# A change to a kernel

A Trainium2 kernel in Tile. Each change is traced through the code before it is run; then its result is given, and at the end why.

## The inputs

From the reference program:

~~~python
D_MODEL = 1024
BATCH = 1
SEQ = 512
DEPTH = 2
DEC_BATCH = 1
DEC_SEQ = 256
PAST_LEN = 128
HEAD_DIM = 64
A_WIDTH = D_MODEL // 2
A_HEADS = A_WIDTH // HEAD_DIM
B_WIDTH = D_MODEL - A_WIDTH
IN_AB = 3 * A_WIDTH + 3 * B_WIDTH
DILATED_BRANCHES = ((128, 1), (512, 4), (2048, 16))
CONV_WIDTH = 3
ROPE_THETA = 500000.0
ROPE_DIM = HEAD_DIM // 4
RWKV_HEAD = 64
RWKV_HEADS = D_MODEL // RWKV_HEAD
DECAY_LORA = 64
AAA_LORA = 64
GATE_LORA = 128
GN_EPS = 64e-5
N_MEM = 256
CA_HEADS = 4
CA_HEAD_DIM = D_MODEL // CA_HEADS
FF_RAW = -(-8 * D_MODEL // 3)
D_FF = -(-FF_RAW // 256) * 256
N_EVEN = (DEPTH + 1) // 2
N_ODD = DEPTH // 2
RMS_EPS = 1e-6
NEG_INF = -1e30
kernel_name = 'hybrid_dilated_conv_rwkv7_encoder'
~~~

The reference program's inputs, by name, type and shape:

~~~text
x_prompt: float32 [1, 512, 1024]
x_sample: float32 [1, 256, 1024]
mem_prompt: float32 [1, 256, 1024]
mem_sample: float32 [1, 256, 1024]
norm_mix: float32 [2, 1024]
norm_cross: float32 [2, 1024]
norm_mem: float32 [2, 1024]
norm_ffn: float32 [2, 1024]
norm_final: float32 [1024]
ab_w_in: float32 [1, 1024, 3072]
ab_w_out: float32 [1, 1024, 1024]
ab_conv: float32 [1, 3, 512]
rw_mu: float32 [1, 6, 1024]
rw_wr: float32 [1, 1024, 1024]
rw_wk: float32 [1, 1024, 1024]
rw_wv: float32 [1, 1024, 1024]
rw_wo: float32 [1, 1024, 1024]
rw_w0: float32 [1, 2, 1024]
rw_w1: float32 [1, 2, 1024, 64]
rw_w2: float32 [1, 2, 64, 1024]
rw_a0: float32 [1, 2, 1024]
rw_a1: float32 [1, 2, 1024, 64]
rw_a2: float32 [1, 2, 64, 1024]
rw_g1: float32 [1, 1024, 128]
rw_g2: float32 [1, 128, 1024]
rw_kk: float32 [1, 1024]
rw_ka: float32 [1, 1024]
rw_rk: float32 [1, 16, 64]
rw_lnx_w: float32 [1, 1024]
rw_lnx_b: float32 [1, 1024]
ca_wq: float32 [2, 1024, 1024]
ca_wkv: float32 [2, 1024, 2048]
ca_wo: float32 [2, 1024, 1024]
ffn_wgu: float32 [2, 1024, 5632]
ffn_wdown: float32 [2, 2816, 1024]
~~~

## The kernel

This version passes the check below. Parts that the changes do not touch are left out, as marked.

~~~python
import copy
import itertools
from contextlib import ExitStack, contextmanager
import concourse.bass as bass
import concourse.tile as tile
from concourse import mybir
from concourse.masks import make_identity
F32 = mybir.dt.float32
F32R = mybir.dt.float32r
I32 = mybir.dt.int32
AF = mybir.ActivationFunctionType
OP = mybir.AluOpType
AX = mybir.AxisListType
PSUM = bass.MemoryType.PSUM
D = 1024
KT = 8
SP, SS = 512, 256
T = SP + SS
SEQS = ((0, SP), (SP, T))
# ... lines 20 to 28 left out
class Net:
# ... lines 30 to 35 left out
        self.W, self.seqs = T, SEQS
        self.slots, self.wide = None, False
# ... lines 38 to 40 left out
    def big(self, name):
        pool, n = self.bigs
        tag, n = ("t", n) if self.slots else ("i", self.small) if name in ("xi", "kvr", "e", "tab") else ("t", n)
        return pool.tile([128, self.W], F32, name=name, tag=tag, bufs=n)
    def at(self, n):
        f = copy.copy(self)
        f.W, f.seqs = n, ((0, n),)
        return f
# ... lines 49 to 54 left out
    def open_x(self, side="right"):
        self.res = self.tc.tile_pool(name="res", bufs=1, side=side, reuse_waits="tile")
# ... lines 57 to 59 left out
    def save_x(self, to, q):
        s0, s1 = SEQS[q]
        for m in range(KT):
            self.nc.sync.dma_start(to[q][m], self.x[m][:, s0:s1])
    def of(self, q):
        s0, s1 = SEQS[q]
# ... lines 66 to 68 left out
    def normed_of(self, q):
        s0, s1 = SEQS[q]
# ... lines 71 to 75 left out
    def open_dense(self, small=3):
        self.dn = ExitStack()
        pool = lambda name, bufs=1, **kw: self.dn.enter_context(self.tc.tile_pool(name=name, bufs=bufs, reuse_waits="tile", **kw))
        self.wp = pool("wp", 2)
        self.xsp = pool("xsp")
        self.nrm = pool("nrm")
        self.bigs, self.small = (pool("bigs"), NBIG), small
        self.open_psum()
    def open_psum(self):
        self.pd = ExitStack()
        pool = lambda name, bufs: self.pd.enter_context(self.tc.tile_pool(name=name, bufs=bufs, space=PSUM, reuse_waits="tile"))
# ... lines 87 to 92 left out
    def phase(self, name="ph"):
        with self.tc.tile_pool(name=name, bufs=1, reuse_waits="tile") as p:
# ... lines 95 to 97 left out
    def consts(self):
        nc, a = self.nc, self.a
        self.ident = self.cst.tile([128, 128], F32, name="ident")
# ... lines 101 to 113 left out
    def p(self, name, i, m):
        c = self.col[name] + i * 8 + m
        return self.par[:, c:c + 1]
# ... lines 117 to 144 left out
    def square(self, m, x, acc=None, quick=False):
        nc = self.nc
        if m == 0:
            acc = self.nrm.tile([128, self.W], F32, name="acc", bufs=1)
            nc.scalar.activation(acc, x, AF.Square)
        else:
            sq = self.big("sq")
# ... lines 152 to 156 left out
    def rstd(self, acc, spread=True):
        nc, n = self.nc, self.W // 128
        ps = self.sm(8)
        acc = acc if type(acc) is tuple else (acc,)
# ... lines 161 to 175 left out
        return self.slots.tile([128, 514], F32, name="f" + n, bufs=8)
    def split(self, src, g=None, tag="xs", bufs=16):
        nc = self.nc
        hi, lo = self.pair(tag, bufs)
        if g is None:
            nc.scalar.copy(hi, src)
            nc.vector.tensor_sub(lo, src, hi.bitcast(F32))
        else:
            nc.scalar.activation(hi, src, AF.Copy, scale=g)
            nc.vector.scalar_tensor_tensor(lo, src, g, hi.bitcast(F32), op0=OP.mult, op1=OP.subtract)
        return hi, lo
    def norm_in(self, name, l):
        out, ps = [], None
# ... lines 189 to 196 left out
    def wcols(self, w, r0, nk, c0, n, keep=None):
# ... lines 198 to 203 left out
        W = min(n, 2048 // nk // 128 * 128 if nk > 1 else 512)
        cw = min(W, 1024 // max(2, nk) // 128 * 128)
        for g0 in range(c0, c0 + n, W):
            g = min(W, c0 + n - g0)
            raw = self.wp.tile([128, nk, W], F32, name="wraw", bufs=2)
            nc.sync.dma_start(raw[:, :, :g], w[r0:r0 + nk * 128, g0:g0 + g].rearrange("(k p) c -> p k c", p=128))
            for j in range(0, g, cw):
                m = min(cw, g - j)
                parts = []
                for k0 in range(0, nk, -(-nk // 2)):
                    k1 = min(nk, k0 - (-nk // 2))
                    hi = self.wp.tile([128, k1 - k0, cw], F32R, name="whi", bufs=4)
                    lo = self.wp.tile([128, k1 - k0, cw], F32R, name="wlo", bufs=4)
# ... lines 217 to 219 left out
                for i in range(0, m, 128):
                    if keep:
                        low = self.kept((*keep, (g0 + j + i) // 128), nk)
# ... lines 223 to 225 left out
    def wtiles(self, seq):
        nc = self.nc
        pool = self.slots or self.ph
        def load():
            for parts, nk, *scale in seq:
                for k0 in range(0, nk, 4):
                    n = min(4, nk - k0)
                    raw = (self.slot("a")[:, :512].rearrange("p (k c) -> p k c", c=128) if self.wide else
                           pool.tile([128, 4, 128], F32, name="traw", bufs=2))
# ... lines 235 to 242 left out
                    hi = pool.tile([128, 4, 128], F32R, name="thi", bufs=3)
                    lo = pool.tile([128, 4, 128], F32R, name="tlo", bufs=3)
# ... lines 245 to 257 left out
        ps = [self.pmm.tile([128, self.W], F32, name="mm") for _ in ws]
# ... lines 259 to 262 left out
    def mm(self, ps, w, xs, start=True, stop=True):
        for _ in self.mms(ps, w, xs, start, stop):
# ... lines 265 to 269 left out
    def mms(self, ps, w, xs, start=True, stop=True):
        nc = self.nc
        n = len(xs) if type(xs) is list else KT
        for k in range(n):
            xh, xl = xs[k] if type(xs) is list else next(xs)
# ... lines 275 to 281 left out
    def ffn(self, l, given=None, groups=((0, 8), (8, 16), (16, 22)), keep=None, outs=None):
# ... lines 283 to 285 left out
        low = ("gu",) if given else None
# ... lines 287 to 290 left out
        else:
            xs, acc = self.norm_in("norm_ffn", l)
# ... lines 293 to 329 left out
    def ffn_down(self, l, h0, hid, low=None):
# ... lines 331 to 335 left out
    def ffn_small(self, l, x, hid, part, h):
# ... lines 337 to 339 left out
        xs, acc = self.norm_in("norm_ffn", l)
# ... lines 341 to 353 left out
        for h0 in range(h, NH, 4):
            h1 = min(h0 + 4, NH)
            for j in range(h0, h1):
# ... lines 357 to 369 left out
                hi, lo = hid[j - h0]
# ... lines 371 to 378 left out
    def mem_norm(self):
        nc, acc = self.nc, None
        src = [self.a["mem"][128 * m:128 * m + 128] for m in range(KT)]
        for m in range(KT):
            t = self.big("mst")
            nc.sync.dma_start(t, src[m])
            acc = self.square(m, t, acc)
# ... lines 386 to 395 left out
    def mem_kv(self, l):
        nc, a = self.nc, self.a
        kvd = self.kvd[l]
        hl = []
        for m in range(KT):
            t = self.slots.tile([128, 512], F32, name="traw", bufs=2) if self.slots else self.big("mst")
# ... lines 402 to 418 left out
    def ca(self, l, kv):
        nc, a = self.nc, self.a
        KV = {}
        def load(h):
            for m in (2 * h, 2 * h + 1):
                for i, n in ((m, "K"), (KT + m, "V")):
                    t = self.at(512).big("kvr")
                    nc.sync.dma_start(t, self.kvd[l][i])
                    hl = [kv.tile([128, 512], F32R, name=n + s, bufs=2 if n == "K" else 3) for s in "hl"]
# ... lines 428 to 431 left out
        xs, acc = self.norm_in("norm_cross", l)
# ... lines 433 to 444 left out
        def attend(h, st):
            q = st["q"]
            pT = [self.ph.tile([128, 2, T], F32R, name="pT" + s, bufs=1) for s in "hl"]
            def turn(p, t2):
# ... lines 449 to 452 left out
                hi, lo = cut(pT, slice(None), slice(t2 * 256, t2 * 256 + 256))
# ... lines 454 to 507 left out
    def mixer0_tables(self, pool):
# ... lines 509 to 513 left out
        ts = [self.at(512).big("tab") for _ in range(3)]
# ... lines 515 to 532 left out
    def mixer0(self):
# ... lines 534 to 537 left out
        ps = None
# ... lines 539 to 560 left out
        def proj(col, scale=1.0):
# ... lines 562 to 583 left out
        def keys(p, o):
            z = rotary(proj(512 + p * 128))
            hi = [self.ph.tile([128, T], F32R, name="qk", bufs=12) for _ in heads]
            lo = [self.ph.tile([128, T], F32R, name="qk", bufs=12) for _ in heads]
# ... lines 588 to 602 left out
        def turned(o):
            v = o["v"]
            V = o["V"] = [self.ph.tile([128, 6, 128], F32R, name="V" + s, bufs=1) for s in "hl"]
            for h in range(2):
# ... lines 607 to 609 left out
                hi, lo = cut(V, slice(3 * h, 3 * h + 3))
                nc.scalar.copy(hi, ps)
                nc.vector.tensor_sub(lo, ps, hi.bitcast(F32))
        def attend(p, o):
            q, k = o["q"], o["k"]
            py = self.pmm.tile([128, T], F32, name="py", bufs=1)
            def turn(e, pT, hs, s0, t, n):
# ... lines 617 to 619 left out
                hi, lo = cut(pT, slice(0, n // 128), slice(t % 2 * 128, t % 2 * 128 + 128))
# ... lines 621 to 656 left out
        def conv(p, o):
# ... lines 658 to 664 left out
            for s0, s1 in SEQS:
                for j, x, y in ((0, 0, 1), (2, 1, 0)):
                    to = h[:, s0 + y:s1 - x]
# ... lines 668 to 671 left out
        def out(p, o):
            wa = self.wcols(w_out, p * 128, 1, 0, D)
# ... lines 674 to 682 left out
        part = lambda f, p: f(p, st[p])
# ... lines 684 to 689 left out
        weave((part(keys, 0), 2))
        weave((part(values, 0), 1))
# ... lines 692 to 695 left out
        weave((attends(), 52), (itertools.chain(*dense), 70), (mem_norm, 32, 12))
        weave((part(out, 3), 4))
# ... lines 698 to 700 left out
    def mixer1_tables(self, c):
        nc = self.nc
        self.tri = c.tile([128, 2, 128], F32, name="tri2")
        with self.tc.tile_pool(name="tri", bufs=1) as t:
# ... lines 705 to 707 left out
            for d in range(2):
                for r in range(2):
                    for q in range(2):
                        strict = q == d
                        nc.vector.tensor_scalar(tri[64 * r:64 * r + 64, d, 64 * q:64 * q + 64],
                                                v[64 * r:64 * r + 64, 64 * q:64 * q + 64],
                                                float(64 * (q - r) + strict), None, op0=OP.is_ge)
            nc.vector.tensor_copy(self.tri[:, 0, :], tri[:, 0, :])
            nc.vector.tensor_copy(self.tri[:, 1, 64:128], tri[:, 1, 64:128])
            nc.vector.tensor_copy(self.tri[:, 1, 0:64][:, ::-1], tri[:, 1, 0:64])
        self.gmu = c.tile([128, 2, 48], F32, name="gmu")
# ... lines 719 to 728 stand in the diff
        self.lane = c.tile([128, 2], F32, name="lanes")
        nc.vector.tensor_reduce(self.lane[:, 0:1], self.id32[:, 0:16], axis=AX.X, op=OP.add)
        nc.vector.tensor_reduce(self.lane[:, 1:2], self.id32[:, 16:32], axis=AX.X, op=OP.add)
        self.head0 = c.tile([128, 8, 64], mybir.dt.bfloat16, name="head0")
        nc.vector.memset(self.head0, 1.0)
# ... lines 734 to 736 left out
        nc.vector.tensor_scalar(self.ka[:, 0, :], self.par[:, k0:k0 + 8], 0.5, None, op0=OP.mult)
        nc.vector.tensor_scalar(self.ka[:, 1, :], self.par[:, k0:k0 + 8], -0.5, 1.0, op0=OP.mult, op1=OP.add)
        self.half = c.tile([128, 4, 8], F32, name="half")
        for i, nm in enumerate(("rw_w0", "rw_a0")):
            k0 = self.col[nm]
            nc.vector.tensor_scalar(self.half[:, 2 * i:2 * i + 2, :].rearrange("p a b -> p (a b)"),
                                    self.par[:, k0:k0 + 16], 0.5, None, op0=OP.mult)
    def rwkv_in(self, x, save, L):
# ... lines 745 to 753 left out
        def shift(m):
# ... lines 755 to 758 left out
            else:
                z = self.ph.tile([128, n + 2], F32, name=f"xn{m}")
# ... lines 761 to 763 left out
            nc.vector.scalar_tensor_tensor(z[:, 1:n + 1], s, self.p("norm_mix", 1, m), rstd, op0=OP.mult, op1=OP.mult)
            nc.gpsimd.tensor_add(x[m], z[:, 0:n], z[:, 2:n + 2])
        def mixed(i, tag="xs", bufs=16):
            for m in range(KT):
                if not xn[m]:
                    shift(m)
                t = self.big("xi")
                nc.scalar.activation(t, xn[m][:, 1:n + 1], AF.Copy, scale=self.mu[:, 0, 8 * i + m:8 * i + m + 1])
                nc.vector.scalar_tensor_tensor(t, x[m], self.mu[:, 1, 8 * i + m:8 * i + m + 1], t, op0=OP.mult, op1=OP.add)
                yield self.split(t, tag=tag, bufs=bufs)
        if self.slots:
            nxt, r = [], []
            for _ in self.small_low(x, L, mixed(FULL[0][1]), r, nxt):
# ... lines 777 to 779 left out
            return
        lora = self.wtiles([([w[0], w[1]] if len(w.shape) == 3 else [w], KT)
                            for w in (a[w][0] for w in ("rw_g1", "rw_w1", "rw_a1"))])
        def low(i):
            ps = self.pmm.tile([128, n], F32, name="mm")
# ... lines 785 to 791 stand in the diff
            ps = [(self.pmm.tile([128, n], F32, name="mm"), wc) for wc in itertools.islice(wcs, 3)]
            xs = []
            for m, xm in enumerate(mixed(i)):
                xs.append(xm)
                for t, wc in ps:
                    for _ in self.mms(t, wc[m:m + 1], [xm], m == 0, m == KT - 1):
                        pass
                yield
            for m in range(KT):
# ... lines 801 to 805 left out
                z = self.big("pt")
                nc.scalar.copy(z, t)
                nc.sync.dma_start(save[c, m], z)
                yield
        lows = itertools.chain(*[low(i) for i in LOW])
        fulls = [full(c, i) for c, i in FULL]
        p = -(-8 // PIECE[n])
        for _ in take(fulls[0], KT + 3):
            pass
        for _ in take(lows, p):
            pass
        weave((fulls[0], 3 + 5 * p), (lows, 2 * p))
        for g in fulls[1:]:
            yield from g
    def low_end(self, i, to, ps):
        nc = self.nc
        if LOW[i] == "a":
            nc.scalar.copy(to, ps)
        else:
            nc.scalar.activation(to, ps, AF.Tanh, scale=0.5 if LOW[i] == "g" else 1.0)
        if LOW[i] == "g":
            nc.vector.tensor_scalar(to, to, 0.5, 0.5, op0=OP.mult, op1=OP.add)
    def small_low(self, x, L, mix, rstd, nxt):
        nc, n = self.nc, PIECE[self.W]
        xs, sq = [], None
        for m in range(KT):
            xs.append(self.split(x[m]))
            sq = self.square(m, x[m], sq, True)
        yield
        w1 = [self.a[f"rw_{LOW[i]}1"][0] for i in LOW]
        w1 = [[w[0], w[1]] if len(w.shape) == 3 else [w] for w in w1]
        ws = self.wtiles([([p[512 * r:512 * r + 512] for p in w], 4, self.gmu[:, h, KT * i + 4 * r:KT * i + 4 * r + 4])
                          for i, w in zip(LOW, w1) for r in range(2) for h in range(2)])
        for j, i in enumerate(LOW):
            if j == len(LOW) - 1:
                t = self.big("x")
                nc.gpsimd.tensor_copy(t, x[KT - 1])
                x[KT - 1] = t
            ps = [self.pmm.tile([128, self.W], F32, name="mm") for _ in range(2)]
            for r in range(0, KT, 4):
                wr = [[next(ws) for _ in range(4)] for _ in ps]
                for k in range(0, 4, n):
                    for t, w4 in zip(ps, wr):
                        for q in range(k, k + n):
                            self.mm(t, w4[q:q + 1], xs[r + q:r + q + 1], r + q == 0, r + q == KT - 1)
# ... lines 851 to 857 stand in the diff
                rstd.append(self.rstd(sq))
                yield
            nc.gpsimd.tensor_mul(b, b, rstd[0])
            nc.gpsimd.tensor_mul(t, t, rstd[0])
# ... lines 862 to 867 stand in the diff
        for j, (c, i) in enumerate(FULL):
            xs, nxt = nxt, []
            it = mixed(FULL[j + 1][1]) if j + 1 < len(FULL) else iter(())
            w = a["rw_w" + c][0]
# ... lines 872 to 874 left out
            def out(m, ps):
                z = self.big("pt")
                nc.scalar.copy(z, ps)
# ... lines 878 to 883 left out
            pss = [self.pmm.tile([128, self.W], F32, name="mm") for _ in last]
            for r in range(0, KT, 4):
                wr = [[next(ws) for _ in range(4)] for _ in last]
                for k in range(0, 4, n):
                    for m, ps, w4 in zip(last, pss, wr):
                        for q in range(k, k + n):
                            for _ in self.mms(ps, w4[q:q + 1], xs[r + q:r + q + 1], r + q == 0, r + q == KT - 1):
# ... lines 891 to 896 left out
    def rwkv_out(self, z, x):
        nc = self.nc
        zs = []
        for s in z:
            t = self.big("zt")
            nc.sync.dma_start(t, s)
            zs.append(self.split(t))
        yield
        for m, w in enumerate(self.wcols(self.a["rw_wo"][0], 0, 8, 0, D)):
            ps = self.pmm.tile([128, self.W], F32, name="mm")
            yield from self.mms(ps, w, zs)
            t = self.big("xt")
# ... lines 909 to 912 left out
    def rwkv_out_part(self, k0, zs, x):
        for m, w in enumerate(self.wcols(self.a["rw_wo"][0], 128 * k0, len(zs), 0, D)):
            ps = self.pmm.tile([128, self.W], F32, name="mm")
            for _ in self.mms(ps, w, zs):
                pass
            self.nc.vector.tensor_add(x[m], x[m], ps)
    def head_rsqrt(self, sq, eps, scale, clamp, big, pool):
# ... lines 920 to 926 stand in the diff
        if clamp is None:
            nc.vector.tensor_scalar(w[:, :8], f, scale, eps, op0=OP.mult, op1=OP.add)
        else:
            nc.vector.tensor_scalar(w[:, :8], f, clamp, None, op0=OP.max)
        y = self.rsqrt_of(w, 8)
        bc = big("bc2").rearrange("p (t h c) -> p t h c", t=4, h=2)
        nc.scalar.copy(bc, y[:, :8].rearrange("p (t h) -> p t h", h=2).unsqueeze(3).to_broadcast([128, 4, 2, 64]))
        out = pool.tile([128, 512], F32, name="e")
# ... lines 935 to 941 stand in the diff
        units = [(0, [(p, slice(0, 512))]) for p in range(8)]
        units += [(1, [(p, slice(0, 256)), (p + 1, slice(256, 512))]) for p in range(0, 8, 2)]
        last, tc = [None], self.tc
        steps = ([(s, s, 0, s, 7 - s) for s in range(8)],
                 [(4 * c + s, 4 - 4 * c + s, c, s, 3 - s) for s in range(4) for c in range(2)])
        NG = 4
        t6 = lambda name: ph.tile([128, 8 * 65], F32, name=name, tag="t", bufs=6)[:, :W]
        tt = lambda name: self.tl.tile([128, W], F32, name=name, tag="tt", bufs=3)
        c8 = lambda t: t.rearrange("p (c t) -> p c t", c=NC_)
        flat = lambda t: t.rearrange("p a t -> p (a t)")
        lohi = [slice(0, 64), slice(64, 128)]
        quart = lambda d, i: slice(64 * d + 32 * i, 64 * d + 32 * i + 32)
        rc = lambda c: slice(W - c.stop, W - c.start)
        X_ = [ph.tile([128, 16, 128], F32, name=f"Xinv{i}") for i in range(2)]
        XL = ph.tile([128, 16, 32], F32, name="XL0")
        for X in X_:
            nc.vector.memset(X, 0.0)
        S_ = [ph.tile([128, 2, 128], F32, name=f"S{i}") for i in range(4)]
        for S in S_:
            nc.vector.memset(S, 0.0)
# ... lines 962 to 983 stand in the diff
            sq = t6("kksq")
            nc.scalar.activation(sq, kk, AF.Square)
            yield
            AR = []
            BK = []
# ... lines 989 to 999 stand in the diff
                return th
            for d in range(2):
                rv = (lambda t: t[:, ::-1]) if d else (lambda t: t)
                sg = second(0, d)
                nc.scalar.activation(sg, sg, AF.Copy, scale=0.5, bias=0.5)
                cu = t6("cu")
                nc.vector.tensor_tensor_scan(cu, self.head0.rearrange("p c t -> p (c t)"), sg, 0.0, OP.mult, OP.add)
                yield
                E = ph.tile([128, NC_ * 65], F32, name="E", tag="t", bufs=6).rearrange("p (c t) -> p c t", c=NC_)
                nc.gpsimd.memset(E[:, :, 0:1], 1.0)
                nc.scalar.activation(E[:, :, 1:65], c8(cu), AF.Exp, scale=-KAPPA)
                Ei = cu
                nc.scalar.activation(Ei, cu, AF.Exp, scale=KAPPA)
                nc.gpsimd.tensor_copy(dec[:, 8 * d:8 * d + 8], E[:, :, 64])
                if d == 0:
                    nkk = kk
                    rn = self.head_rsqrt(sq, 0.0, 1.0, 1e-24, t6, self.pp)
                    nc.vector.scalar_tensor_tensor(nkk, kk, -1.0, rn, op0=OP.mult, op1=OP.mult)
                yield
                bk = ph.tile([128, NC_, 2, 64], F32, name=f"bk{d}", bufs=3 - d)
                ar = ph.tile([128, NC_, 2, 64], F32, name=f"ar{d}", bufs=3 - d)
                AR.append(ar)
                nc.gpsimd.tensor_mul(ar[:, :, d, :], c8(rv(nkk)), E[:, :, 0:64])
                to = ar[:, :, 1 - d, :]
                nc.gpsimd.tensor_mul(to[:, :, ::-1] if d else to, c8(rv(r)), E[:, :, 1:65])
                th = second(1, d)
                yield
                ka = t6("kka")
                nc.vector.scalar_tensor_tensor(ka, th, 1.0, rv(nkk), op0=OP.add, op1=OP.mult)
                nc.vector.scalar_tensor_tensor(bk[:, :, d, :], c8(ka), -0.5, c8(Ei), op0=OP.mult, op1=OP.mult)
                for p, c in parts:
                    to = th[:, rc(c) if d else c]
                    nc.scalar.activation(to, to, AF.Identity, scale=self.ka[:, 0, p:p + 1], bias=self.ka[:, 1, p:p + 1])
                yield
                nc.gpsimd.tensor_mul(th, th, rv(k))
                nc.vector.tensor_mul(bk[:, :, 1 - d, :], c8(th), c8(Ei))
                if d == 0:
                    ks = th
                else:
                    nc.gpsimd.tensor_add(ks, ks, th[:, ::-1])
# ... lines 1040 to 1052 stand in the diff
            o["G"] = []
            AR, BK = o["AR"], o["BK"]
            o["X"] = X_[u % 2]
            st = steps[units[u][0]]
            for i in range(NG):
                gt = ph.tile([128, 2, 2, 2, 128], F32, name="G", bufs=7)
                ps = [self.pg.tile([128, 2, 2, 128], F32, name=f"g{h}") for h in range(2)]
                for j in range(2):
                    for d in range(2):
                        c = st[2 * i + j][d]
                        for h in range(2):
                            nc.tensor.matmul(ps[h][:, j, d, :], lhsT=flat(BK[d][lohi[h], c]), rhs=flat(AR[d][lohi[h], c]),
# ... lines 1065 to 1067 left out
                o["G"].append(gt)
                for q in range(4):
                    d, f = q // 2, (q % 2) * 32
                    qs = slice(32 * q, 32 * q + 32)
                    nc.scalar.copy(XL[qs, 4 * i:4 * i + 4, :].rearrange("p (s h) i -> p s h i", h=2),
# ... lines 1073 to 1077 left out
            xt = ph.tile([128, 16, 32], F32, name="lane", tag="Y", bufs=1)
            nc.vector.transpose(xt.rearrange("p m (a s) -> p m a s", a=2), XL.rearrange("p u (a m) -> p m a u", a=2))
            xr = ph.tile([128, 32, 16], F32, name="xr", tag="xr", bufs=1)[:, :16]
            nc.vector.scalar_tensor_tensor(xr, xt[:, :, 0:16], self.lane[:, 0:1], xt[:, :, 16:32], op0=OP.mult, op1=OP.add)
# ... lines 1082 to 1115 left out
        def merge(u, o):
# ... lines 1117 to 1139 left out
            for d in range(2):
                nc.scalar.copy(X[quart(d, 0), :, quart(d, 1)], ps[quart(d, 0)])
            yield
        def scan(u, o):
            q, parts = units[u]
            st = steps[q]
            AR, BK, dec, G, X = o["AR"], o["BK"], o["dec"], o["G"], o["X"]
            v2 = ph.tile([128, NC_, 2, 64], F32, name="v2", bufs=1)
            for p, c in parts:
                b = slice(c.start // 64, c.stop // 64)
                v = v2[:, b, 1, :]
                nc.sync.dma_start(v, rkv[q]["v", p].rearrange("p (c t) -> p c t", t=64))
                nc.scalar.copy(v2[:, b, 0, :], v[:, ::-1, ::-1])
            y = o["y"] = tt("y")
            todo = [0]
            def pour():
                todo[0] += rate[2 + u] / 24
                while todo[0] >= 1:
                    todo[0] -= 1
                    with tc.issue_after(last[0].ins):
                        next(fill, None)
            def mm(o, lhsT, rhs, start=False):
                last[0] = nc.tensor.matmul(o, lhsT=lhsT, rhs=rhs, start=start, stop=False, skip_group_check=True)
            def ahead(i):
                g = st[2 * i:2 * i + 2]
                uv = ph.tile([128, 2, 2, 128], F32, name="uv", bufs=2)
                ps = self.pe.tile([128, 2, 128], F32, name="e")
# ... lines 1167 to 1173 stand in the diff
                    for d in range(2):
                        nc.tensor.transpose(ps[:, j, d, :], flat(BK[d][:, s[d]]), self.ident)
                nc.scalar.copy(bt, ps)
                return uv, bt
            state, left = {}, {}
# ... lines 1179 to 1182 left out
            for i in range(NG):
                uv, bt = nxt
                for j in range(2):
                    s0, s1, ch, before, after = st[2 * i + j]
                    cd = (s0, s1)
# ... lines 1188 to 1190 left out
                    for h in range(2):
                        for d in range(2):
                            mm(P[lohi[d], lohi[h]], G[i][:, j, h, d, lohi[d]], uv[:, j, d, lohi[h]], h == 0)
                    if before:
                        for d in range(2):
                            mm(P[lohi[d]], AR[d][:, cd[d], d, :], S0[:, d, :])
                    pour()
                    R = ph.tile([128, 128], F32, name="R", bufs=1)
                    nc.scalar.copy(R, P)
                    for h in range(2):
                        mm(U[:, lohi[h]], X[:, 4 * i + 2 * j + h, :], R[:, lohi[h]])
                    nc.scalar.copy(uv[lohi[0], j, 0, :], U[lohi[0]])
# ... lines 1203 to 1205 left out
                    if after:
                        for d in range(2):
                            for h in range(2):
                                mm(Z[lohi[h], d, :], bt[:, j, d, lohi[h]], uv[:, j, d, lohi[h]])
                        S1 = S_[2 * ch + before % 2]
                        for h in range(2):
                            to = S1[lohi[h], :, lohi[h]]
                            if before:
                                nc.vector.tensor_add(to, Z[lohi[h]], left[ch][lohi[h]])
                            else:
                                nc.vector.tensor_copy(to, Z[lohi[h]])
                    ycols = [slice(64 * n, 64 * n + 64) for n in (s0, 7 - s1)]
                    for d in range(2):
                        for h in range(2):
                            mm(ybank[lohi[h], ycols[d]], uv[:, j, d, lohi[h]], G[i][:, j, h, d, lohi[1 - d]], fresh[h])
# ... lines 1221 to 1224 left out
                    if after:
                        state[ch] = S1
                        if after > 1:
                            left[ch] = ph.tile([128, 2, 64], F32, name="Sd", bufs=2)
                            c, w = s0 + 1, 8 + s1 - s0
                            for h in range(2):
                                nc.gpsimd.tensor_mul(left[ch][lohi[h]], S1[lohi[h], :, lohi[h]],
                                                     dec[lohi[h], c:c + w + 1:w].unsqueeze(2).to_broadcast([64, 2, 64]))
                    if j == 0 and i + 1 < NG:
                        nxt = ahead(i + 1)
                    pour()
                    yield
            nc.scalar.copy(y, ybank)
# ... lines 1238 to 1249 stand in the diff
            nc.vector.tensor_mul(y, y, self.head_rsqrt(sq, 64e-5, 1.0 / 64, None, tt, self.pp))
            for p, c in parts:
# ... lines 1252 to 1259 stand in the diff
                if u < NU - 1:
                    nc.sync.dma_start(zs[q][p], z)
            yield
        NU = len(units)
        st = [{} for _ in range(NU)]
        part = lambda f, u: f(u, st[u]) if 0 <= u < NU else iter(())
        more = lambda n: (take(fill, int(n + .5)), n + 1)
        rate = [n * r / sum(f) for n, f in zip(self.fill_len(), FILL) for r in f]
# ... lines 1268 to 1274 stand in the diff
        for n in "krv":
            t = ph.tile([128, W], F32, name="io" + n, bufs=1)
            for c in (slice(0, SS), slice(SS, 2 * SS)):
                nc.sync.dma_start(t[:, c], zs[1][len(z)])
                z.append(t[:, c])
# ... lines 1280 to 1285 left out
    def fill(self, l, f, xsave, rkv, L, zs):
        nc = self.nc
        hid = [f.slot("a").bitcast(F32R) for j in range(4)]
        hid = [(t[:, 0:256], t[:, 256:512]) for t in hid]
        x = [t[:, 256 * j:256 * j + 256] for t in [f.slot("a") for m in range(KT // 2)] for j in range(2)]
        for m in range(KT):
            nc.sync.dma_start(x[m], xsave[1][m])
        yield from f.ffn_small(0, x, hid, self.xpart, EARLY)
        for m in range(KT):
            nc.sync.dma_start(xsave[1][m], x[m])
        yield
        yield from f.rwkv_in(x, rkv[1], L[1])
        f = f.at(512)
        yield from f.mem_kv(l)
        yield from f.rwkv_out([zs[0][m] for m in range(KT)], xsave[0])
    def mixer1(self, l=1):
        tc, nc = self.tc, self.nc
        with tc.tile_pool(name="spill", bufs=1, space=bass.MemoryType.DRAM) as dram:
            dt = lambda n, w: dram.tile([128, w], F32, name=n)
            xsave = self.xsave
# ... lines 1306 to 1315 stand in the diff
                self.of(1).ffn_down(0, 0, self.hid)
                tc.cur_priority += 100
                self.save_x([None, self.xpart], 1)
                for _ in g:
                    pass
# ... lines 1321 to 1323 left out
            f = self.at(SS)
            with tc.tile_pool(name="lora", bufs=1, side="right") as lora, \
                    tc.tile_pool(name="fill", bufs=1, side="right", reuse_waits="tile") as f.slots:
                f.nrm, f.bigs = f.slots, (f.slots, 2)
# ... lines 1328 to 1341 stand in the diff
                for (s0, s1), src in zip(SEQS[::-1], xsave[::-1]):
                    for m in range(KT):
                        nc.sync.dma_start(self.x[m][:, s0:s1], src[m])
                f.wide, f.pmm, x = True, self.pmm, [x[:, SP:] for x in self.x]
                f.rwkv_out_part(0, z[:6], x)
                f.rwkv_out_part(6, z[6:], x)
    def ffn_end(self, l, hid, outs):
        nc = self.nc
        ws = list(self.wcols(self.a["ffn_wdown"][l], DFF - 128 * len(hid), len(hid), 0, D))
        for q, (s0, s1) in enumerate(SEQS):
            f = self.of(q)
            hl = [(h[:, s0:s1], l[:, s0:s1]) for h, l in hid]
            acc = None
            for m in range(KT):
                ps = f.pmm.tile([128, f.W], F32, name="mm")
                f.mm(ps, ws[m], hl)
                nc.vector.tensor_add(f.x[m], f.x[m], ps)
                acc = f.square(m, f.x[m], acc, True)
            rstd = f.rstd(acc)
            for m in range(KT):
                g = self.p("norm_final", 0, m)
                nc.vector.scalar_tensor_tensor(f.x[m], f.x[m], g, rstd, op0=OP.mult, op1=OP.mult)
                nc.sync.dma_start(outs[q][m * 128:m * 128 + 128, :], f.x[m])
def cut(p, *i):
    return [t[(slice(None), *i)] for t in p]
# ... lines 1367 to 1370 left out
        for _ in range(max(1, int(n))):
            if next(g, True) is not None:
                return
        for _ in range(max(1, int(1 / n))):
            yield
def take(g, n):
    for _ in range(n):
# ... lines 1378 to 1380 left out
def weave(*parts):
    parts = [[s[0] if s else 0, n, g] for g, n, *s in parts]
    while parts:
        q = min(parts, key=lambda q: q[0] / q[1])
        q[0] += 1
        if next(q[2], True) is not None:
            parts.remove(q)
def go(n, xs, ys):
    dram = n.ctx.enter_context(n.tc.tile_pool(name="kvd", bufs=1, space=bass.MemoryType.DRAM))
# ... lines 1390 to 1392 left out
    n.xsave = [[dram.tile([128, s1 - s0], F32, name=f"xsave{q}{m}") for m in range(KT)] for q, (s0, s1) in enumerate(SEQS)]
# ... lines 1394 to 1396 left out
    def cross(l):
        with n.tc.tile_pool(name="kv", bufs=1) as kvp:
            with n.phase():
                n.ca(l, kvp)
    with n.tc.tile_pool(name="m0c", bufs=1) as n.m0c, n.phase():
# ... lines 1402 to 1406 left out
    n.hsp = n.tc.tile_pool(name="hs", bufs=1, reuse_waits="tile")
# ... lines 1408 to 1429 left out
LOW = {5: "g", 1: "w", 4: "a"}
# ... lines 1431 to 1462 left out
~~~

## The check

Each version is built for the chip and then run in the instruction-level simulator with its race detector on. The run must end, and the outputs must be finite and agree with the reference within bounds. A version can fail by a data race, a semaphore race, a deadlock, NaN or inf, wrong values, a read of memory that it has not written, or a refusal by the build. The simulator fills memory that was never written with NaN and refuses most reads of bytes that still belong to an earlier tile. Tile gives a tile its slot at its first write; tiles of one tag take their slots in the order in which the code first writes them, while other ready work may be reordered; a deadlock over slots is found when the kernel is built.

## Change 1, to the kernel above

~~~diff
--- before.py
+++ after.py
@@ -719,10 +719,16 @@
         n = self.col["norm_mix"] + KT
         self.nc.gpsimd.tensor_mul(self.gmu.rearrange("p a (i m) -> p (a i) m", m=KT), self.mu.rearrange("p a (i m) -> p (a i) m", m=KT),
                              self.par[:, n:n + KT].unsqueeze(1).to_broadcast([128, 12, KT]))
-        self.blk = c.tile([128, 128], F32, name="blk")
-        nc.vector.memset(self.blk, 0.0)
-        for h in range(2):
-            nc.vector.memset(self.blk[64 * h:64 * h + 64, 64 * h:64 * h + 64], 1.0)
+        self.blk = c.tile([128, 2], F32, name="blk")
+        self.blkr, self.cen = [c.tile([128, 128], F32R, name=n) for n in ("blkr", "cen")]
+        with self.tc.tile_pool(name="blks", bufs=1) as t:
+            blk = t.tile([128, 128], F32, name="blkt")
+            nc.vector.memset(blk, 0.0)
+            for h in range(2):
+                nc.vector.memset(blk[64 * h:64 * h + 64, 64 * h:64 * h + 64], 1.0)
+            nc.vector.tensor_copy(self.blk, blk[:, 0:128:64])
+            nc.scalar.copy(self.blkr, blk)
+            nc.vector.scalar_tensor_tensor(self.cen, blk, -1.0 / 64, self.ident, op0=OP.mult, op1=OP.add)
         self.id32 = c.tile([128, 32], F32, name="id32")
         for q in range(4):
             nc.vector.tensor_copy(self.id32[32 * q:32 * q + 32, :], self.ident[32 * q:32 * q + 32, 32 * q:32 * q + 32])
@@ -785,7 +791,11 @@
             yield from self.mms(ps, lora, mixed(i, "xl", 8))
             t = self.big("pt")
             self.low_end(i, t, ps)
-            nc.sync.dma_start(L["wag".index(LOW[i])], t)
+            if LOW[i] == "g":
+                nc.sync.dma_start(L["g"], t)
+            else:
+                for to, part in zip(L[LOW[i]], self.split(t, tag="xl", bufs=8)):
+                    nc.sync.dma_start(to, part.bitcast(F32))
             yield
         def full(c, i):
             wcs = self.wcols(a["rw_w" + c][0], 0, 8, 0, D, (c,))
@@ -851,7 +861,7 @@
                     if j == len(LOW) - 1:
                         nxt += itertools.islice(mix, n)
                     yield
-            t, b = L["wag".index(LOW[i])], self.big("pt")
+            t, b = L["g"] if LOW[i] == "g" else self.big("pt"), self.big("pt")
             nc.scalar.copy(t, ps[0])
             nc.scalar.copy(b, ps[1])
             if j == 0:
@@ -862,6 +872,12 @@
             nc.gpsimd.tensor_add(t[:, 1:], t[:, 1:], b[:, :-1])
             nc.gpsimd.tensor_add(t[:, :-1], t[:, :-1], b[:, 1:])
             self.low_end(i, t, t)
+            if LOW[i] != "g":
+                hi, lo = [p.bitcast(F32R) for p in (self.nrm.tile([128, self.W], F32, name="acc", bufs=1), self.big("pt"))]
+                nc.scalar.copy(hi, t)
+                nc.vector.tensor_sub(lo, t, hi.bitcast(F32))
+                for to, part in zip(L[LOW[i]], (hi, lo)):
+                    nc.sync.dma_start(to, part.bitcast(F32))
         yield
     def small_in(self, mixed, nxt, save):
         nc, a, n = self.nc, self.a, PIECE[self.W]
@@ -920,7 +936,7 @@
         nc = self.nc
         ps = pool.tile([128, 4, 2], F32, name="e")
         for t in range(4):
-            nc.tensor.matmul(ps[:, t, :], lhsT=sq[:, t * 128:(t + 1) * 128], rhs=self.blk[:, 0:128:64],
+            nc.tensor.matmul(ps[:, t, :], lhsT=sq[:, t * 128:(t + 1) * 128], rhs=self.blk,
                              start=True, stop=True)
         w = self.tp.tile([128, 16], F32, name="rs_w")
         f = ps.rearrange("p t h -> p (t h)")
@@ -935,7 +951,7 @@
         for t in range(4):
             nc.tensor.transpose(out[:, t * 128:(t + 1) * 128], bc[:, t].rearrange("p h c -> p (h c)"), self.ident)
         return out
-    def mixer1_scan(self, L, rkv, zs, bvs, fill):
+    def mixer1_scan(self, L, Ld, rkv, zs, bvs, fill):
         nc, a, ph = self.nc, self.a, self.ph
         KAPPA = 0.6065306597126334
         W, NC_ = 512, 8
@@ -962,22 +978,30 @@
         def wide(lhsT, rhs, pool):
             ps = pool.tile([128, W], F32, name="e")
             for (c, l), r in zip(lhsT, rhs):
-                nc.tensor.matmul(ps[:, c], lhsT=l, rhs=r, start=True, stop=True)
+                n = len(l)
+                for i in range(n):
+                    nc.tensor.matmul(ps[:, c], lhsT=l[i], rhs=r[i], start=i == 0, stop=i == n - 1)
             return ps
+        ranks = {}
+        def low(q):
+            if q not in ranks:
+                s0, s1 = SEQS[q]
+                ranks[q] = {n: [ph.tile([128, SP], F32R, name=f"l{n}{d}", bufs=1)[:, :s1 - s0] for d in range(2)] for n in "wa"}
+                for n, ts in ranks[q].items():
+                    for d, t in enumerate(ts):
+                        for i, p in enumerate(Ld[q][n]):
+                            nc.sync.dma_start(t[64 * i:64 * i + 64].bitcast(F32), p[64 * d:64 * d + 64])
+            return ranks[q]
         def prep(u, o):
             q, parts = units[u]
             np_, p0 = len(parts), parts[0][0]
-            Lq = L[q]
+            Lq = low(q)
             io = {}
             for n in ("k", "r", "v"):
                 io[n] = ph.tile([128, W], F32, name="io" + n, bufs=1)
                 for p, c in parts:
                     nc.sync.dma_start(io[n][:, c], rkv[q][n, p])
             k, r, v = io["k"], io["r"], io["v"]
-            w2 = ph.tile([128, 2, 256], F32, name="w2r", bufs=1)
-            for i, n in enumerate(("rw_w2", "rw_a2")):
-                for d in range(2):
-                    nc.sync.dma_start(w2[64 * d:64 * d + 64, i, :128 * np_], a[n][0, d][:, 128 * p0:128 * (p0 + np_)])
             kk = t6("kk")
             for p, c in parts:
                 nc.scalar.activation(kk[:, c], k[:, c], AF.Copy, scale=self.p("rw_kk", 0, p))
@@ -989,11 +1013,24 @@
             dec = ph.tile([128, 2 * NC_], F32, name="dec", bufs=3)
             o.update(AR=AR, BK=BK, dec=dec)
             ks = None
+            w2s, order = [], [(i, d) for d in range(2) for i in range(2)]
+            def fetch():
+                if order:
+                    i, d = order.pop(0)
+                    w2 = [ph.tile([128, 256], F32R, name="w2" + s, bufs=1)[:, :128 * np_] for s in "hl"]
+                    raw = ph.tile([128, 256], F32, name="w2r", bufs=1)[:, :128 * np_]
+                    for rows in lohi:
+                        nc.sync.dma_start(raw[rows], a[("rw_w2", "rw_a2")[i]][0, d][:, 128 * p0:128 * (p0 + np_)])
+                    nc.scalar.copy(w2[0], raw)
+                    nc.vector.tensor_sub(w2[1], raw, w2[0].bitcast(F32))
+                    w2s.append(w2)
+            fetch()
             def second(i, d):
-                rows = lohi[d]
                 th = t6("th")
-                ps = wide([(c, w2[rows, i, 128 * j:128 * j + 128]) for j, (p, c) in enumerate(parts)],
-                          [Lq[i][rows]] * np_, self.pp)
+                l, w2 = Lq["wa"[i]][d], w2s.pop(0)
+                ps = wide([(c, [t[:, 128 * j:128 * j + 128] for t in w2]) for j, (p, c) in enumerate(parts)],
+                          [(l, l)] * np_, self.pp)
+                fetch()
                 for p, c in parts:
                     to = th[:, rc(c)][:, ::-1] if d else th[:, c]
                     nc.scalar.activation(to, ps[:, c], AF.Tanh, scale=0.5, bias=self.half[:, 2 * i + d, p:p + 1])
@@ -1040,13 +1077,13 @@
                 BK.append(bk)
                 yield
             nc.gpsimd.tensor_mul(ks, ks, r)
-            rks = []
+            hi, lo = t6("kh").bitcast(F32R), t6("kl").bitcast(F32R)
             for p, c in parts:
-                rk = ph.tile([128, 128], F32, name="rk", bufs=2)
-                nc.vector.tensor_scalar_mul(rk, self.blk, self.p("rw_rk", 0, p))
-                rks.append((c, rk))
+                nc.scalar.activation(hi[:, c], ks[:, c], AF.Copy, scale=self.p("rw_rk", 0, p))
+                nc.vector.scalar_tensor_tensor(lo[:, c], ks[:, c], self.p("rw_rk", 0, p), hi[:, c].bitcast(F32),
+                                               op0=OP.mult, op1=OP.subtract)
             bv = t6("bv")
-            nc.vector.tensor_mul(bv, wide(rks, [ks[:, c] for _, c in parts], self.pp), v)
+            nc.vector.tensor_mul(bv, wide([(slice(0, W), [self.blkr] * 2)], [(hi, lo)], self.pp), v)
             nc.sync.dma_start(bvs[u], bv)
             yield
         def inverse(u, o):
@@ -1167,7 +1204,7 @@
                 for j, s in enumerate(g):
                     nc.tensor.transpose(ps[:, j, :], flat(v2[:, s[0]]), self.ident)
                 for d in range(2):
-                    nc.scalar.activation(uv[:, :, d, :], ps, AF.Copy, scale=self.blk[:, 64 - 64 * d:65 - 64 * d])
+                    nc.scalar.activation(uv[:, :, d, :], ps, AF.Copy, scale=self.blk[:, 1 - d:2 - d])
                 bt = ph.tile([128, 2, 2, 128], F32, name="BT", bufs=2)
                 ps = self.pe.tile([128, 2, 2, 128], F32, name="e")
                 for j, s in enumerate(g):
@@ -1238,12 +1275,16 @@
         def tail(u, o):
             q, parts = units[u]
             y = o["y"]
+            g2 = self.tl.tile([128, 256], F32, name="g2", bufs=1)[:, :128 * len(parts)]
+            nc.sync.dma_start(g2, a["rw_g2"][0][:, 128 * parts[0][0]:128 * (parts[-1][0] + 1)])
+            hi, lo = tt("yh").bitcast(F32R), tt("yl").bitcast(F32R)
+            nc.scalar.copy(hi, y)
+            nc.vector.tensor_sub(lo, y, hi.bitcast(F32))
+            yield
+            ps = wide([(slice(0, W), [self.cen] * 2)], [(hi, lo)], self.pp)
+            nc.vector.tensor_copy(y, ps)
             bv = tt("bv2")
             nc.sync.dma_start(bv, bvs[u])
-            g2 = self.tl.tile([128, 256], F32, name="g2", bufs=1)[:, :128 * len(parts)]
-            nc.sync.dma_start(g2, a["rw_g2"][0][:, 128 * parts[0][0]:128 * (parts[-1][0] + 1)])
-            ps = wide([(slice(0, W), self.blk)], [y], self.pp)
-            nc.vector.scalar_tensor_tensor(y, ps, -1.0 / 64, y, op0=OP.mult, op1=OP.add)
             sq = tt("ysq")
             nc.scalar.activation(sq, y, AF.Square)
             yield
@@ -1252,8 +1293,8 @@
                 nc.scalar.activation(y[:, c], y[:, c], AF.Identity, scale=self.p("rw_lnx_w", 0, p), bias=self.p("rw_lnx_b", 0, p))
             nc.gpsimd.tensor_add(y, y, bv)
             yield
-            ps = wide([(c, g2[:, 128 * j:128 * j + 128]) for j, (p, c) in enumerate(parts)],
-                      [L[q][2]] * len(parts), self.pp)
+            ps = wide([(c, [g2[:, 128 * j:128 * j + 128]]) for j, (p, c) in enumerate(parts)],
+                      [[L[q]["g"]]] * len(parts), self.pp)
             nc.vector.tensor_mul(y, y, ps)
             o["z"] = [y[:, c] for _, c in parts]
             for (p, c), z in zip(parts, o["z"]):
@@ -1268,7 +1309,7 @@
         weave((part(prep, 0), 12), more(rate[0]))
         weave((part(inverse, 0), 16), (part(prep, 1), 12), more(rate[1]))
         for u in range(NU + 1):
-            weave((part(scan, u), 17), (part(inverse, u + 1), 16), (part(tail, u - 1), 4), (part(prep, u + 2), 12))
+            weave((part(scan, u), 17), (part(inverse, u + 1), 16), (part(tail, u - 1), 5), (part(prep, u + 2), 12))
         for _ in fill:
             pass
         z = []
@@ -1306,10 +1347,11 @@
             zs = [[dt(f"zs{q}{m}", s1 - s0) for m in range(KT)] for q, (s0, s1) in enumerate(SEQS)]
             rkv = [{(n, m): dt(f"{n}{q}{m}", s1 - s0) for n in "rkv" for m in range(KT)} for q, (s0, s1) in enumerate(SEQS)]
             bvs = [dt(f"bvs{u}", 512) for u in range(12)]
-            Ld = [dt(f"l0{n}", SP) for n in "wag"]
+            Ld = [{n: [dt(f"l{q}{n}{s}", s1 - s0) for s in "hl"] for n in "wa"} for q, (s0, s1) in enumerate(SEQS)]
+            Ld[0]["g"] = dt("l0g", SP)
             with self.phase():
                 self.save_x(xsave, 0)
-                g = self.at(SP).rwkv_in([x[:, :SP] for x in self.x], rkv[0], Ld)
+                g = self.at(SP).rwkv_in([x[:, :SP] for x in self.x], rkv[0], Ld[0])
                 for _ in range(2):
                     next(g)
                 tc.cur_priority -= 100
@@ -1328,14 +1370,14 @@
                 self.mixer1_tables(lora)
                 f.gmu = self.gmu
                 with tc.tile_pool(name="tail", bufs=1, side="right", reuse_waits="tile") as self.tl, self.phase(), ExitStack() as c:
-                    L = [[lora.tile([128, s1 - s0], F32, name=f"l{q}{n}") for n in "wag"] for q, (s0, s1) in enumerate(SEQS)]
-                    for d, t in zip(Ld, L[0]):
-                        nc.sync.dma_start(t, d)
+                    L = [dict(g=lora.tile([128, s1 - s0], F32, name=f"l{q}g")) for q, (s0, s1) in enumerate(SEQS)]
+                    nc.sync.dma_start(L[0]["g"], Ld[0]["g"])
+                    L[1].update(Ld[1])
                     pool = lambda name, bufs: c.enter_context(tc.tile_pool(name=name, bufs=bufs, space=PSUM, reuse_waits="tile"))
                     f.pmm = f.psm = pool("fmm", 2)
                     for n in ("pg", "pc", "pe", "py", "pp"):
                         setattr(self, n, pool(n, 1))
-                    y = self.mixer1_scan(L, rkv, zs, bvs, self.fill(l, f, xsave, rkv, L, zs))
+                    y = self.mixer1_scan(L, Ld, rkv, zs, bvs, self.fill(l, f, xsave, rkv, L, zs))
                     z = [f.split(t) for t in y]
                 self.open_x("left")
                 self.open_dense(2)
~~~

### Trace

1. The diff, hunk by hunk.
   - Tables: `self.blk` shrinks to [128, 2]. `blkr` and `cen` are new F32R [128, 128] tiles, made from a temporary `blkt`.
   - `rwkv_in.low`: the "w" and "a" results are split through tag "xl" and stored as two DRAM halves; "g" is stored to `L["g"]`.
   - `small_low`, first hunk: `t` is `L["g"]` for "g", otherwise `self.big("pt")`; `b` is still `self.big("pt")`.
   - `small_low`, second hunk: for "w" and "a", `hi` uses tag "acc" (bufs=1), `lo` another `self.big("pt")`, then two DMAs.
   - `head_rsqrt`: rhs becomes the whole of `self.blk`.
   - `mixer1_scan`: new argument `Ld`; `wide` takes lists; `low(q)` fills l-tiles; `fetch` fills "w2h", "w2l" and "w2r".
   - `prep` end: `hi`/`lo` in t6 replace "rk". `ahead`: scale column index 1-d.
   - `tail`: centring by `cen`, with tt tiles "yh"/"yl" and one more yield; weave weight 5.
   - `mixer1`: `Ld` becomes dicts, and `L` keeps only "g" in SBUF, plus `L[1].update(Ld[1])`.

2. Tables. `blk[:, 0:128:64]` reads columns 0 and 64. Column 0 is 1 on partitions 0-63 and column 64 is 1 on 64-127. The old scale slice for d=0 was column 64, and the new one is column 1, the same data; d=1 gives column 0. `cen` is identity minus 1/64 on each block, symmetric, with entries 63/64 and -1/64, both exact in few bits. All of these are SBUF operands, and writes precede reads. This closes.

3. `low` at W=512. Does the extra "xl" pair run out of slots? "xl" has 8 bufs, and the eight input pairs are consumed by `yield from self.mms(ps, lora, mixed(i, "xl", 8))` before `self.split(t, tag="xl", bufs=8)`. Two slots come free as the matmuls finish, and the DMAs out release the new pair. Nothing after the split holds "xl" while waiting on it. Closed.

4. `small_low`, the tag of `big`. In the fill, `f.nrm, f.bigs = f.slots, (f.slots, 2)` and `tag, n = ("t", n) if self.slots else ...`. So every `big` tile there, whatever its name ("x", "xi", "pt", "sq"), shares tag "t" with exactly two slots. `LOW = {5: "g", 1: "w", 4: "a"}` gives the order g, w, a.
   - Trip j=0, "g". The expression parses as `(L["g"] if ... else ...), self.big("pt")`, so `t` is in `lora` and, of these two, only `b` takes a "t" slot.
   - Trip j=1, "w". `t` and `b` both come from `big`, so two of two. After `tensor_add(t[:, :-1], t[:, :-1], b[:, 1:])`, `b` is finished. `lo` is first written by `tensor_sub(lo, t, hi...)`, while `t` is still read, and can take the slot `b` released. Slots come from a free pool, so two suffice.

5. Trip j=2, "a", the last. At its start `t = self.big("x")`, `nc.gpsimd.tensor_copy(t, x[KT - 1])`, `x[KT - 1] = t`. That tile takes one "t" slot. How long does it live? `x` is the list that `mixed` closes over. Its reads are `scalar_tensor_tensor(t, x[m], ...)`, and `shift(7)` writes `x[m]` by `nc.gpsimd.tensor_add(x[m], ...)`.
   - During j=2, `nxt += itertools.islice(mix, n)` runs `mixed(FULL[0][1])`, n items at each of 8/n trips, so all eight for the first full. Each uses an "xi" tile in the other slot, released after its split.
   - `small_in` then makes `it = mixed(FULL[j + 1][1])` for the following fulls, and these read `x[7]` again. `FULL` has more than one entry, since r, k and v are all read by `prep` from `rkv`. So `x[7]` stays live past the whole of `small_low`.

6. What must be live together at the end of trip j=2? The code writes `nc.scalar.copy(t, ps[0])` and then `nc.scalar.copy(b, ps[1])`. With `x[7]` in slot A, `t` takes slot B. `b` then needs a third slot. Slot B is freed only after the last reader of `t`, but `t` is combined with `b` in `nc.gpsimd.tensor_add(t[:, 1:], t[:, 1:], b[:, :-1])` and read later by the split. Slot A is freed only after the later `mixed` passes, whose outputs use "xi" tiles, of the same tag and first written after `b`. Since tiles of one tag are first written in code order, none of those can go ahead of `b`.

7. Could the holder be released some other way? The old code had `t` in `lora`, so x[7] plus `b` came to two, exactly the bufs; that resolves why 2 was enough. The left-out lines of `shift` (755 to 758) would have to rebind `x[7]` to remove it, but the printed `tensor_add(x[m], ...)` and the read of `x[m]` in `mixed` address the list entry that now holds the "t" tile. `f.at` copies the same `bigs`, and `big` itself is printed in full. A third slot does not exist. The cycle is: `b` waits on a release of `t` or `x[7]`, and both wait on work that follows `b`.

8. Remaining places. The "acc" slot for `hi`: `sq` is last read by `self.rstd(sq)` in trip j=0, before the first `hi` in trip j=1, and each `hi` ends with its DMA. Closed by the single buffer being drained in order.

9. `low(q)`: tile d holds hi rows on partitions 0-63 and lo rows on 64-127, and `raw` repeats the weights in both halves, so w2h and w2l contracted over 128 rows give all four products. `order` is (0,0), (1,0), (0,1), (1,1), matching the calls `second(0,0)`, `second(1,0)`, `second(0,1)`, `second(1,1)`. With bufs=1, each `fetch` follows the `wide` that last reads the previous pair. For q=1 the l-tiles replace those of q=0 after unit 7's last `second`.

10. `wide` in `prep`: two matmuls accumulate with start on the first, stop on the second, over 512 fp32 columns. That is one bank, the limit the Trainium skill's PSUM page gives. In two-part units the next column group starts only after the previous one has finished, so a cleared written bit does not disturb a partial sum. t6 near the end holds `ks`, `hi`, `lo`, `bv` of six slots. In `tail`, `y`, "yh", "yl" fill three tt slots, and "bv2" waits on the released split; `scan` of the next unit asks for its own `y`, but the hi/lo pair drains without it.

11. SBUF growth in `ph` is about 8 KiB of l-tiles, against about 6 KiB taken out of `lora`; the total cannot be formed from the printed lines.

12. Ranking. The slot shortage in trip j=2 holds on every schedule: three tiles of tag "t" must be live together with two slots. It is met when slots are allocated, before any simulated value exists. The arithmetic of the split matmuls and the table changes close. The forecast is a deadlock over slots found when the kernel is built.

Verdict before the run: it deadlocks (chance of passing: 5 in 100).

### Result

The version passed the check. It also gave the right result on a Trainium2 chip.

## Why change 1 passed

A near version deadlocked:

~~~text
DeadlockException: Deadlock detected!
Tile fa_16517 (needed by I-16518, InstMemset from kernel.py::768) is waiting for a slot of tag 'fa' (without tag= or offset=, a tile's tag is its name) of pool 'fill' (bufs=8); all of that tag's slots are held by fa_11444, fa_16316, fa_16327, fa_16367, fa_16378, fa_16466, fa_16477, fa_16506.
Tile pt_16279 (needed by I-16281, InstTensorTensor from kernel.py::878) is waiting for a slot of tag 't' of pool 'fill' (bufs=2); all of that tag's slots are held by pt_16269, pt_16278.
[cut]
~~~

From that version to this one:

~~~diff
--- before.py
+++ after.py
@@ -874,5 +874,5 @@
             self.low_end(i, t, t)
             if LOW[i] != "g":
-                hi, lo = self.big("pt").bitcast(F32R), self.big("pt").bitcast(F32R)
+                hi, lo = [p.bitcast(F32R) for p in (self.nrm.tile([128, self.W], F32, name="acc", bufs=1), self.big("pt"))]
                 nc.scalar.copy(hi, t)
                 nc.vector.tensor_sub(lo, t, hi.bitcast(F32))
~~~

The tightest place is tag "t" of pool `fill`, with two slots. In trip "w", `t` and `b` take both. `b` is dead after the second `tensor_add`, so one more tile fits, not two. `hi` therefore goes to `self.nrm.tile([128, self.W], F32, name="acc", bufs=1)`; `sq`, the earlier "acc" tile, is last read by `self.rstd(sq)` in trip "g". `lo` takes `b`'s slot.

The near version drew `hi` from `self.big("pt")` too. Counting ids back from I-16281, `pt_16269` is likely `t`, `pt_16278` is `hi`, and `pt_16279` is `lo`: a third live tile, needed by the subtraction that must finish before either holder is released. `fa_16517` waits behind it: likely the eighth `shift`, whose slot `fa_11444` still holds old `x[7]`, because the copy `big("x")` queues behind `lo` in tag "t".

In trip "a" the "x" tile likely lives only until `shift(7)` reads it. All eight `mixed` items are drawn before `t` and `b`, so two slots serve again.

The rule is the two-slot count in the code and first writes in code order, confirmed by the message.

The trace in hindsight. Step 5 went wrong, and steps 6, 7 and 12 rest on it: "`x[7]` stays live past the whole of `small_low`". It was assumed that `x[m]` in `nc.gpsimd.tensor_add(x[m], z[:, 0:n], z[:, 2:n + 2])` is still the copied tile.

Printed code points the other way. `slot` makes tiles `[128, 514]`, and with n=256 that fits 258 columns for `z` plus 256 for a new `x[m]`, though the lines that would cut it so are left out. `shift` reads its input under the name `s`, not as the written `x[m]`. Eight such tiles fill all bufs=8, so the old x slots must be given back, which is likely the purpose of copying `x[KT - 1]` out. The copy is therefore short-lived, and step 7's assertion that the list entry "now holds the "t" tile" fails after `shift(7)`.

Steps 4 and 8 had the decisive facts right: `lo` takes `b`'s slot and "acc" is free.

To carry over. When a change adds temporaries to a tag with few slots, count live tiles per trip up to each tile's last read. Before giving a copied list entry a long life, check from tile widths and slot counts whether a later write to that entry goes to new storage.
